# A change to a kernel

A Trainium2 kernel in raw Bass. Each change is traced through the code before it is run; then its result is given, and at the end why.

## The inputs

From the reference program:

~~~python
D_MODEL = 1024
BATCH = 1
SEQ = 256
DEPTH = 1
HG_HEADS = 8
HG_DK = 128
HG_DV = D_MODEL // HG_HEADS
HG_CHUNK = 32
NSA_HEADS = 8
NSA_GROUPS = 2
NSA_REP = NSA_HEADS // NSA_GROUPS
NSA_DK = 128
NSA_DV = 128
CMP_BLOCK = 32
CMP_STRIDE = 16
CMP_HIDDEN = 128
SLC_BLOCK = 64
SLC_TOPK = 16
WINDOW = 512
Q_BLOCK = 64
FORCE_SCORE = 1e4
REL_BUCKETS = 32
REL_MAX_DIST = 128
N_GROUPS = 4
EXP_PER_GROUP = 8
N_EXPERTS = N_GROUPS * EXP_PER_GROUP
TOPK_IN_GROUP = 2
D_EXPERT = D_MODEL // 2
MOE_BLOCK = 128
ALPHA = (2 * DEPTH) ** 0.25
BETA = (8 * DEPTH) ** -0.25
SPLITS = (HG_HEADS * HG_DK, HG_HEADS * HG_DK, HG_HEADS * HG_DV, HG_HEADS * HG_DV,
          NSA_HEADS * NSA_DK,
          NSA_GROUPS * NSA_DK, NSA_GROUPS * NSA_DV,
          NSA_GROUPS * NSA_DK, NSA_GROUPS * NSA_DV,
          NSA_GROUPS * NSA_DK, NSA_GROUPS * NSA_DV,
          3 * NSA_HEADS, D_MODEL, D_MODEL)
D_IN = sum(SPLITS)
N_MEM = 256
HEAD_DIM = 64
ATT_HEADS = 4
CONV_WIDTH = 384
def setup_inputs(seed=0):
    out = dict(first_inputs(seed))
    for name, value in second_inputs(seed + 1).items():
        if name != "x":
            out[name + "_2"] = value
    return out
def setup_inputs(seed=0):
    import zlib
    import numpy as np
    out = dict(_drawn_inputs(seed))
    spreads = {}
    factors = {'b_in': 4.49,
     'hg_lb_logits': 2.859,
     'hg_norm_w': 3.356,
     'cmp_pos_k': 8.0,
     'cmp_w1_k': 3.097,
     'cmp_b1_k': 64.0,
     'cmp_pos_v': 7.038,
     'cmp_b1_v': 8.0,
     'router_grp_b': 8.0,
     'router_exp_b': 3.375,
     'norm_mem_g_2': 8.0,
     'conv_b_2': 25.287,
     'conv_ln_b_2': 51.697,
     'k_k_2': 43.848,
     'lnx_g_2': 13.402,
     'lnx_b_2': 64.0,
     'conv_ln_g_2': 8.0,
     'k_a_2': 2.706,
     'norm_ffn_g_2': 6.839,
     'r_k_2': 2.795}
    for name, (base, spread) in spreads.items():
        noise = np.random.default_rng([zlib.crc32(name.encode()), seed]).standard_normal(out[name].shape)
        drawn = base * np.exp(spread * noise) if base else spread * noise
        out[name] = __import__('jax').numpy.asarray(drawn.astype(out[name].dtype))
    for name, factor in factors.items():
        out[name] = (out[name] * factor).astype(out[name].dtype)
    return out
~~~

## The kernel

This version passes the check below. Parts that the changes do not touch are left out, as marked.

~~~python
from contextlib import ExitStack
import numpy as np
import concourse.bass as bass
from concourse import mybir
F32 = mybir.dt.float32
ALU = mybir.AluOpType
ACT = mybir.ActivationFunctionType
AX = mybir.AxisListType
P = 128
D = 1024
KC = D // P
T = 256
# ... lines 13 to 18 left out
HEADS = 8
CHUNK = 32
# ... lines 21 to 23 left out
NBLK = 15
DECAY = 0.606531
def pack(parts):
    cols, at = {}, 0
    for k, v in parts.items():
        cols[k] = (at, v.shape[1])
        at += v.shape[1]
    return cols, np.concatenate([v.astype(np.float32) for v in parts.values()], 1)
def constants():
    t = np.arange(P)
    same = (t[:, None] // CHUNK) == (t[None, :] // CHUNK)
    return pack({
        "ident": np.eye(P),
        "upto": same & (t[:, None] <= t[None, :]),
        "scan": np.tile((np.arange(T) % CHUNK != 0), (P, 1)),
# ... lines 39 to 44 stand in the diff
def causal():
    q = np.arange(T).reshape(TT, P).T
    return np.where(q[:, :, None] >= np.arange(T)[None, None, :], 0.0, NEG).reshape(P, TT * T).astype(np.float32)
def buckets():
    n = np.maximum(255 - np.arange(2 * T), 0)
    nf = np.maximum(n, 1).astype(np.float32)
    large = 16 + (np.log(nf / np.float32(16)) / np.float32(np.log(8.0)) * np.float32(16)).astype(np.int32)
    bucket = np.where(n < 16, n, np.minimum(large, 31))
    one = np.zeros((32, 2 * T), np.float32)
    one[bucket, np.arange(2 * T)] = 1
    return one
def scan_masks():
    t = np.arange(P)
    i, j = t[:, None], t[None, :]
    same = i // CHUNK == j // CHUNK
    parts = {"bone": i // 64 == j // 64, "slot": np.tile(np.arange(CAP), (P, 1))}
    for d, late in enumerate((i > j, i < j)):
# ... lines 62 to 68 left out
    return pack(parts)
CST, CST_A = constants()
MSK, MSK_A = scan_masks()
MSK0 = MSK["strictT0"][0]
PER_D = MSK["strictT1"][0] - MSK0
UP0 = 4
VA = dict(b=0, mg=52, l0=68, l1=76, hgn=84, nmix=92, nmem=100, nffn=108)
# ... lines 76 to 85 stand in the diff
def build(nc, A, out, dumps=None, plan2=True):
    with ExitStack() as ctx:
        def sb(name, n):
            return ctx.enter_context(nc.sbuf_tensor(name, [P, n], F32))
        sems = {}
        def S(name):
            if name not in sems:
                sems[name] = ctx.enter_context(nc.semaphore(name))
            return sems[name]
        ring = sb("ring", RING * TILE)
        brow = sb("brow", 3 * 512)
        xs = sb("xs", 2048)
        hTs = sb("hTs", 2048)
        cst = sb("cst", CST_A.shape[1])
# ... lines 100 to 106 stand in the diff
        ps = ctx.enter_context(nc.psum_tensor("ps", [P, BANKS * 512], F32))
        relrow = nc.dram_tensor("relrow", (HEADS, P, 2 * T), F32, kind="Internal").ap()
        def C(name, rows=P):
            a, n = CST[name]
            return cst[0:rows, a:a + n]
        def arena(i, n=1):
            return AR[:, i * 2048:(i + n) * 2048]
        def v3(ap, b):
            return ap.rearrange("p (b c) -> p b c", b=b)
        def v4(ap, b, c):
            return ap.rearrange("p (b c d) -> p b c d", b=b, c=c)
        def col(stack, i):
            return colv[:, stack * 128 + i:stack * 128 + i + 1]
        def mid(ap, n):
            return ap.unsqueeze(1).to_broadcast([ap.shape[0], n, ap.shape[1]])
        def last(ap, n):
            return ap.unsqueeze(len(ap.shape)).to_broadcast(list(ap.shape) + [n])
        plan, at = {}, 0
        for name, n in PLAN1 + PLAN2:
            plan[name] = at
            at += n
        def J(name, i=0):
            return plan[name] + i
        def bank(j, n=512, rows=P):
            return ps[0:rows, (j % BANKS) * 512:(j % BANKS) * 512 + n]
        full = [S(f"bank{b}_full") for b in range(BANKS)]
        free = [S(f"bank{b}_free") for b in range(BANKS)]
        def is_full(eng, j):
            eng.wait_ge(full[j % BANKS], j // BANKS + 1)
        def is_out(eng, j):
            eng.wait_ge(free[j % BANKS], j // BANKS + 1)
        def all_out(eng, name, n):
            for i in range(n):
                is_out(eng, J(name, i))
        def frees(ins, j):
            return ins.then_inc(free[j % BANKS], 1)
        def kxn(src, c0, n=512):
            return src[:, c0:c0 + n].rearrange("(k p) n -> p k n", p=P)
        w = []
        wi, bi = A["w_in"], A["b_in"]
        for i in range(4):
            w.append(("ada", kxn(A["ada_w"], 512 * i), (8, 512), A["ada_b"][:, 512 * i:512 * i + 512]))
        for name, c0, n, biased in (("q", 0, 2, 0), ("f", 1024, 2, 0), ("v", 2048, 2, 1), ("g", 3072, 2, 1),
                                    ("nq", 4096, 2, 0), ("kvc", 5120, 1, 0), ("kvs", 5632, 1, 1),
                                    ("kvw", 6144, 1, 1)):
            for i in range(n):
                c = c0 + 512 * i
                w.append((name, kxn(wi, c), (8, 512), bi[:, c:c + 512] if biased else None))
        w.append(("gate", kxn(wi, 6656, 24), (8, 24), bi[:, 6656:6680]))
        for s in "kv":
            w.append(("cw1", A[f"cmp_w1_{s}"].rearrange("(i d) h -> d i h", d=P), (32, 128), None))
        w.append(("cw2", None, (2, 128), None))
        for c0 in (6680, 7192, 7704, 8216):
            w.append(("mg", kxn(wi, c0), (8, 512), None))
        for s in ("w_br_hg", "w_br_nsa"):
            for i in range(2):
# ... lines 163 to 170 stand in the diff
        R2 = len(w)
        w.append(("mem", None, (16, 256), None))
        for i in range(5):
            w.append(("in2", kxn(A["w_in_2"], 512 * i), (8, 512), None))
        w.append(("up2", None, (3, 384), None))
        for i in range(2):
            w.append(("wout2", kxn(A["w_out_2"], 512 * i), (8, 512), None))
        w.append(("router2", kxn(A["w_router_2"], 0, 16), (8, 16), None))
        N2 = len(w)
        def slot(n, shape):
            a, b = shape
            o = (n % RING) * TILE
            return ring[:, o:o + a * b].rearrange("p (a b) -> p a b", a=a)
        loaded = [S(f"slot{s}_loaded") for s in range(RING)]
        freed = [S(f"slot{s}_freed") for s in range(RING)]
# ... lines 186 to 191 left out
        biased = [i for i, t in enumerate(w) if t[3] is not None]
# ... lines 193 to 196 left out
        hT = v3(hTs[:], KC)
        ident = C("ident")
        stacks = v3(arena(8)[:, 0:512], 4)
        onehot = arena(9)[0:32, 0:512]
        relsb = arena(9)[0:HEADS, 512:1024]
        cbc = v3(arena(7)[:, 0:1024], 8)
        mod1 = v3(arena(5), 2)
        xn = v3(arena(6), TT)
        Q, F, L, B, E = (v3(arena(i), HEADS) for i in range(5))
        V, G = v3(arena(5), TT), v3(arena(6), TT)
        NQ = v3(arena(8), HEADS)
        kvc = v3(arena(9)[:, 0:1024], 4)
# ... lines 209 to 215 stand in the diff
        KE, KI, KT = F, E, v3(arena(2), TT)
        AT = arena(3).rearrange("p (u t) -> p u t", u=16)
        VM = arena(4).rearrange("p (b t c v) -> p b t c v", b=2, t=TT, c=NC4)
        SH = v4(arena(7), 2, 8)
        O = v4(arena(1), TT, HEADS)
        OHT = v3(arena(4), KC)
        neg = arena(3)[:, 0:512]
        BM = v4(arena(5, 2), HEADS, TT)
# ... lines 224 to 230 stand in the diff
        h2 = v3(arena(8), TT)
        rt = arena(4)
        WB = v3(arena(0, 4), NE1)
        silu = v3(arena(4)[:, 1024:2048], 4)
        hid = v4(arena(7), 2, 4)
        lnr2 = v3(arena(8), 2)
        gates = v3(st[:, 0:48], TT)
        dec = v3(st[:, 48:112], HEADS)
        bns = v4(st[:, 112:136], TT, 2)
        mv = v3(st[:, 136:140], TT)
        rstd = st[:, 140:142]
        rel = st[0:32, 142:150]
        ss = v3(st[:, 150:166], TT)
        nmx = v4(st[:, 166:178], 2, TT)
        sums = v4(st[:, 178:190], 2, TT)
        rs = v4(st[:, 190:202], 2, TT)
# ... lines 247 to 249 left out
        def prob(h, t, kind):
            p, n = probs(h), P * (t + 1)
            if kind == 0:
                return p[:, 768 + NBLK * t:768 + NBLK * t + NBLK]
# ... lines 254 to 260 left out
        def jO(h):
            return J("head", 3 * h + 4 if h < HEADS - 1 else 3 * h + 2)
        def jS(h, i):
            return J("nsa", i if h == 0 else 3 + 7 * (h - 1) + i)
        def jG(h):
            return J("nsa", 7 * h + 6 if h < HEADS - 1 else 7 * h + 3)
        def jT(h, i):
            return jG(h) + 1 + i
        ones_row = ident[0:1, 0:1].to_broadcast([1, P])
        def small(o, n):
            return v3(rt[:, 512 + o:512 + o + TT * n], TT)
        lg, oh4, el2, oh1, oh2, comb = (small(o, n) for o, n in ((0, 36), (72, 4), (80, 32), (144, 32), (208, 32), (272, 32)))
        rt_exp = small(336, 4)
        gmax, gkm, m1, m2, rt_d = (rt[:, 856 + 2 * i:858 + 2 * i] for i in range(5))
        combT = arena(4)[0:NE1, 0:256]
# ... lines 276 to 285 left out
        def all_out_heads(eng):
            for h in range(HEADS):
# ... lines 288 to 300 left out
        MIX = hT
# ... lines 302 to 321 left out
        decc = v3(st[:, 48:60], 3)
        shift0 = st[:, 60:72]
# ... lines 324 to 359 left out
        def _(sp):
            sp.dma_start(x, A["x"].rearrange("(t p) d -> p t d", p=P)).then_inc(S("x_loaded"), 16)
            def plain_tile(n):
# ... lines 363 to 372 left out
                elif name == "router":
                    sp.dma_start(dst[:, :, 0:4], kxn(A["router_grp_w"], 0, 4)).then_inc(arrive, 16)
                    sp.dma_start(dst[:, :, 4:36], kxn(A["router_exp_w"], 0, 32)).then_inc(arrive, 16)
                elif name == "mem":
                    sp.dma_start(dst[:, 0:8, :], kxn(A["w_mk_2"], 0, 256)).then_inc(arrive, 16)
                    sp.dma_start(dst[:, 8:16, :], kxn(A["w_mv_2"], 0, 256)).then_inc(arrive, 16)
# ... lines 379 to 419 left out
            def tile2(e, m, at):
# ... lines 421 to 423 left out
                sp.dma_start(slot(N2 + at, (4, 1024)), src).then_inc(loaded[(N2 + at) % RING], 16)
# ... lines 425 to 441 left out
        def _(pool):
# ... lines 443 to 447 left out
            def rows(name):
# ... lines 449 to 472 left out
                nc.gpsimd.tensor_tensor(dst, src, half, ALU.pow).then_inc(S("rstd_ready"), 1)
# ... lines 474 to 480 left out
            for h in range(HEADS):
                if h >= 2:
                    is_full(pool, jU(h - 2, 1))
                for t in range(TT):
                    nc.gpsimd.tensor_tensor(VM[:, h % 2, t], mid(V[:, t, h * P:(h + 1) * P], NC4),
                                            last(C("chunk"), P), ALU.mult).then_inc(S("vm_ready"), 1)
# ... lines 487 to 502 left out
            def gather1(turn, at):
# ... lines 504 to 506 left out
                cols = bass.ds(turn * CAP1 + CAP1 * at, CAP1) if late else slice(CAP1 * at, CAP1 * at + CAP1)
                nc.gpsimd.tensor_copy(xeb[at % 2], XE1[:, :, cols]).then_inc(S("xe1_ready"), 1)
# ... lines 509 to 527 left out
            for it, (d, t) in enumerate(ITS):
# ... lines 529 to 535 left out
                for lev, m in enumerate((1, 2, 4, 8, 16)):
                    for par in range(2):
# ... lines 538 to 545 left out
                        if lev == 0:
                            pool.wait_ge(S("aot_ready"), 10 * it + par + 1)
                            ptt(unit(1, par), unit(5, par), mid(ident, 3), ALU.add).then_inc(S("xt_first"), 1)
                for pc in range(3):
                    if pc:
                        is_full(pool, jI(it, "gj", 2 * pc - 1))
                    else:
# ... lines 553 to 556 left out
                        if it == 0:
                            all_out(pool, "vt", 2)
                    cm = last(C("chunk"), P)
# ... lines 560 to 562 left out
                    cm4 = C("chunk")
# ... lines 564 to 568 left out
                    ptt(DG[pc % 2], mid(ident, NC4), last(decc[:, pc, :], P), ALU.mult)\
# ... lines 570 to 573 left out
            all_out(pool, "xe", 8)
# ... lines 575 to 585 left out
        def _(act):
# ... lines 587 to 595 left out
            is_full(act, J("cols"))
            for i, r in enumerate(VROWS):
                ins = nc.scalar.copy(colv[:, i * 128:i * 128 + r], bank(J("cols"))[:, i * 128:i * 128 + r])
            frees(ins, J("cols"))
            is_out(act, J("cols"))
            is_full(act, J("rel"))
            frees(nc.scalar.copy(relsb, bank(J("rel"), rows=HEADS)), J("rel"))
            act.wait_ge(S("lb_logit"), 1)
            nc.scalar.activation(lb, lb, ACT.Sigmoid).then_inc(S("lb_sigmoid"), 1)
            for j in range(4):
                is_full(act, J("hT", j))
                frees(nc.scalar.copy(hT[:, 2 * j:2 * j + 2, :], v3(bank(J("hT", j)), 2)), J("hT", j))
            def pair(job, j, dst, func, stack_col):
                is_full(act, job)
                for i in range(2):
                    ins = nc.scalar.activation(dst[:, 2 * j + i, :], v3(bank(job), 2)[:, i, :], func,
                                               bias=col(0, stack_col + 2 * j + i))
                frees(ins, job)
# ... lines 614 to 626 left out
            for j in range(4):
                chunks("nq", j, NQ, ACT.Identity, 32)
            act.wait_ge(S("rel_stored"), 16)
            for j in range(2):
                chunks("kvc", j, kvc, ACT.Identity, 40)
# ... lines 632 to 634 left out
            chunks("ks", 0, ks, ACT.Identity, 44)
            for t in range(TT):
                is_full(act, J("vs", t))
                frees(nc.scalar.copy(VV[:, t, 0, :], bank(J("vs", t), 256)), J("vs", t))
            chunks("kw", 0, kw, ACT.Identity, 48)
            for t in range(TT):
                is_full(act, J("vw", t))
                frees(nc.scalar.copy(VV[:, t, 1, :], bank(J("vw", t), 256)), J("vw", t))
# ... lines 643 to 651 stand in the diff
            frees(nc.scalar.copy(kcmp, bank(J("kcmp"), 30)), J("kcmp"))
            is_full(act, J("vcmp"))
            frees(nc.scalar.copy(vcmp, v3(bank(J("vcmp"), 256, NBLK), 2)), J("vcmp"))
            for j in range(4):
                is_full(act, J("KT", j))
                if j == 0:
                    act.wait_ge(S("ke_ready"), 1)
                for t in range(TT):
                    ins = nc.scalar.copy(KT[:, t, 2 * j * P:(2 * j + 2) * P].rearrange("p (h n) -> p h n", h=2),
                                         v4(bank(J("KT", j)), 2, 2)[:, :, t, :])
                frees(ins, J("KT", j))
            for h in range(HEADS):
                is_full(act, jO(h))
                frees(nc.scalar.copy(O[:, :, h, :], v3(bank(jO(h), 256), TT)), jO(h))
# ... lines 666 to 679 left out
            def carry(h):
                j = jT(h, 0)
                is_full(act, j)
                nc.scalar.copy(arena(1)[:, (h % 2) * 1024:(h % 2) * 1024 + 256], bank(j, 256))
                frees(nc.scalar.copy(arena(1)[0:NBLK, (h % 2) * 1024 + 256:(h % 2) * 1024 + 512],
                                     ps[0:NBLK, (j % BANKS) * 512 + 256:(j % BANKS) * 512 + 512]), j)
                j = jT(h, 1)
                is_full(act, j)
                frees(nc.scalar.copy(arena(1)[:, (h % 2) * 1024 + 512:(h % 2) * 1024 + 1024], bank(j)), j)
                j = jT(h, 2)
                is_full(act, j)
                frees(nc.scalar.copy(ONT[:, h, :], bank(j, 256)), j)
            exps(0)
            for h in range(HEADS):
                if h + 1 < HEADS:
                    exps(h + 1)
                if h < 4:
                    pair(jG(h), h, mgh, ACT.Sigmoid, VA["mg"])
                else:
# ... lines 699 to 707 stand in the diff
            act.wait_ge(S("route_max"), 1)
            nc.scalar.activation(rt_exp, rt_exp, ACT.Exp).then_inc(S("route_exp"), 1)
            act.wait_ge(S("route_top"), 1)
            nc.scalar.activation(rt_d, rt_d, ACT.Exp).then_inc(S("route_exp"), 1)
            is_full(act, J("combT"))
            frees(nc.scalar.copy(combT, bank(J("combT"), T, NE1)), J("combT"))
            for i in range(16):
                is_full(act, J("comb", i))
                frees(nc.scalar.copy(WB[:, 2 * i:2 * i + 2, :], v3(bank(J("comb", i)), 2)), J("comb", i))
# ... lines 717 to 724 left out
            with act.If(fits > 0):
                with act.Fori(0, NE1 // 2) as i:
                    for m in range(2):
# ... lines 728 to 730 left out
                        nc.scalar.copy(HT2, ps[:, m * 512:m * 512 + 512]).then_inc(S("hidT1_ready"), 1)
                        act.wait_ge(S("down1_full"), i * 2 + (m + 1))
                        nc.scalar.copy(YE1[:, 0:512], ps[:, 1024:1536]).then_inc(S("ye10_ready"), 1)
# ... lines 734 to 744 left out
            frees(nc.scalar.copy(kmT, v3(bank(J("km")), 2)), J("km"))
            for t in range(TT):
                is_full(act, J("vm", t))
                frees(nc.scalar.copy(vm[:, t, :], bank(J("vm", t), 256)), J("vm", t))
            for j in range(4):
                is_full(act, J("h3T", j))
                for i in range(2):
                    ins = nc.scalar.activation(hT[:, 2 * j + i, :], v3(bank(J("h3T", j)), 2)[:, i, :], ACT.Copy,
# ... lines 753 to 755 left out
            for j in range(10):
                is_full(act, J("in2", j))
                b = v3(bank(J("in2", j)), 2)
                if j == 0:
                    ins = nc.scalar.copy(qa, b)
                elif j == 1:
                    ins = nc.scalar.copy(CA[:, 0:2, :], b)
                elif j == 2:
                    nc.scalar.copy(CA[:, 2, :], b[:, 0, :])
# ... lines 765 to 767 left out
                else:
                    ins = nc.scalar.copy(PR[:, 2 * j - 8:2 * j - 6, 1:257], b)
# ... lines 770 to 776 left out
            def mcarry(h):
                is_full(act, jM(f"T{h}"))
                frees(nc.scalar.copy(mprobT(h), v3(bank(jM(f"T{h}")), TT)), jM(f"T{h}"))
            def mout(i):
                is_full(act, jM(f"O{i}"))
                frees(nc.scalar.copy(MIX[:, i, :], bank(jM(f"O{i}"), 256)), jM(f"O{i}"))
# ... lines 783 to 820 left out
            for it, (d, t) in enumerate(ITS):
# ... lines 822 to 840 left out
                frees(nc.scalar.copy(RHS[:, :, 64:128], v3(bank(j, 384), 6)), j)
                for par in range(2):
                    j = jI(it, "wu", par)
                    is_full(act, j)
                    frees(nc.scalar.activation(WU[:, :, :, par, :],
                                               v4(bank(j, 384), 3, 2).rearrange("p a w n -> p w a n"), ACT.Copy,
# ... lines 847 to 856 left out
            for j in range(4):
                is_full(act, J("h4T", j))
                for i in range(2):
                    ins = nc.scalar.activation(hT[:, 2 * j + i, :], v3(bank(J("h4T", j)), 2)[:, i, :], ACT.Copy,
# ... lines 861 to 865 left out
            frees(nc.scalar.copy(work, bank(J("affT"), T, NE2)), J("affT"))
# ... lines 867 to 870 left out
            with act.Fori(0, NE2 // 4) as i:
                for j in range(4):
# ... lines 873 to 876 left out
                    nc.scalar.copy(HT2, ps[:, (j % 2) * 512:(j % 2) * 512 + 512]).then_inc(S("hidT_ready"), 1)
                    act.wait_ge(S("down2_tiles"), i * 8 + (2 * j + 2))
                    nc.scalar.copy(YE[:, 0:512], ps[:, 1024:1536]).then_inc(S("ye0_ready"), 1)
        @block.tensor
        def _(pe):
            turn = [0]
            def job(name, i=0):
                return start(J(name, i))
# ... lines 885 to 890 left out
            def fills(ins, j):
                ins.then_inc(full[j % BANKS], 1)
# ... lines 893 to 905 left out
            def mm(o, lhsT, rhs, start=True, stop=True):
                return nc.tensor.matmul(o, lhsT, rhs, start=start, stop=stop)
            def chunk_pair(name, i, wt, c0, src):
                products(job(name, i), wt, c0, src)
            def products(j, wt, c0, src):
                for c in range(2):
                    for k in range(KC):
                        ins = mm(bank(j)[:, c * 256:c * 256 + 256], wt[:, k, c0 + c * P:c0 + (c + 1) * P],
                                 src[:, k, :], k == 0, k == KC - 1)
                fills(ins, j)
            def token_half(name, i, wt, c0, n, src, t, bias=None, o=None, j=None):
                j = job(name, i) if j is None else j
                o = bank(j, n) if o is None else o
                if bias is not None:
                    mm(o, ones_row, bias, True, False)
                for k in range(KC):
                    ins = mm(o, src[:, k, t * P:(t + 1) * P], wt[:, k, c0:c0 + n], bias is None and k == 0, k == KC - 1)
                return ins, j
            def transposes(name, src):
                for j in range(4):
                    b = job(name, j)
                    for c in range(2):
                        for t in range(TT):
                            k = 2 * j + c
                            ins = nc.tensor.transpose(bank(b)[:, c * 256 + t * P:c * 256 + (t + 1) * P],
# ... lines 931 to 944 stand in the diff
                j = job(name, i)
                mm(bank(j), ones_row, brow_at(n)[1], True, False)
                for k in range(KC):
                    ins = mm(bank(j), c[:, k, :], slot(n, (8, 512))[:, k, :], False, k == KC - 1)
                fills(ins, j)
# ... lines 950 to 955 stand in the diff
            for name in ("q", "f"):
                for i in range(2):
                    n = tile(name)
                    for c in range(2):
                        chunk_pair(name, 2 * i + c, slot(n, (8, 512)), 256 * c, hT)
                    done_with(n)
            for name in ("v", "g"):
                for i in range(2):
                    n = tile(name)
                    for t in range(TT):
                        ins, j = token_half(name, 2 * i + t, slot(n, (8, 512)), 0, 512, hT, t, brow_at(n)[1])
                        fills(ins, j)
                    done_with(n)
            for i in range(2):
                n = tile("nq")
                for c in range(2):
                    chunk_pair("nq", 2 * i + c, slot(n, (8, 512)), 256 * c, hT)
                done_with(n)
            n = tile("kvc")
            for c in range(2):
                chunk_pair("kvc", c, slot(n, (8, 512)), 256 * c, hT)
            done_with(n)
            for s in "sw":
                n = tile("kv" + s)
                chunk_pair("k" + s, 0, slot(n, (8, 512)), 0, hT)
                for t in range(TT):
                    ins, j = token_half("v" + s, t, slot(n, (8, 512)), 256, 256, hT, t, brow_at(n)[1][:, 256:512])
                    fills(ins, j)
                done_with(n)
            n = tile("gate")
            j = job("gate")
            for t in range(TT):
                ins, _ = token_half("gate", 0, slot(n, (8, 24)), 0, 24, hT, t, brow_at(n)[1][:, 0:24],
                                    bank(j)[:, 24 * t:24 * t + 24], j)
            fills(ins, j)
            done_with(n)
# ... lines 992 to 1003 stand in the diff
            fills(mm(bank(j, 30), slot(n, (2, 128))[:, 0, :], h1[:, 0, :]), j)
            is_out(pe, J("hid", 1))
            j = job("vcmp")
            for g in range(2):
                ins = mm(bank(j, rows=NBLK)[:, g * P:(g + 1) * P], h1[:, 1, g * NBLK:(g + 1) * NBLK],
                         slot(n, (2, 128))[:, 1, :])
# ... lines 1010 to 1012 left out
            for jj in range(4):
                j = job("KT", jj)
                for c in range(2):
                    for t in range(TT):
                        ins = nc.tensor.transpose(v4(bank(j), 2, 2)[:, c, t, :],
                                                  KE[:, 2 * jj + c, t * P:(t + 1) * P], ident)
                fills(ins, j)
            for jj in range(4):
                j = job("att", jj)
                for c in range(2):
                    for t in range(TT):
                        h = 2 * jj + c
                        ins = mm(v4(bank(j), 2, 2)[:, c, t, :], KI[:, h, t * P:(t + 1) * P], Q[:, h, t * P:(t + 1) * P])
                fills(ins, j)
            def updates(h):
                pe.wait_ge(S("vm_ready"), 2 * (h + 1))
                if h == 0:
                    all_out(pe, "KT", 4)
                for t in range(TT):
                    j = start(jU(h, t))
                    fills(mm(bank(j), KT[:, t, h * P:(h + 1) * P], VM[:, h % 2, t].rearrange("p c v -> p (c v)")), j)
# ... lines 1034 to 1049 left out
            for h in range(HEADS):
                if h + 1 < HEADS:
# ... lines 1052 to 1055 left out
            def scores(h):
                g = h // 4
                j = start(jS(h, 0))
                for t in range(TT):
                    ins = mm(bank(j)[:, NBLK * t:NBLK * t + NBLK], NQ[:, h, t * P:(t + 1) * P],
                             kcmp[:, g * NBLK:(g + 1) * NBLK])
                fills(ins, j)
                for t in range(TT):
                    j = start(jS(h, 1 + t))
                    n = P * (t + 1)
                    for i, k in enumerate((ks, kw)):
                        ins = mm(bank(j)[:, i * n:(i + 1) * n], NQ[:, h, t * P:(t + 1) * P], k[:, g, 0:n])
                    fills(ins, j)
            def weigh(h):
# ... lines 1070 to 1072 left out
                for i, p in enumerate((prob(h, 0, 1), prob(h, 0, 2), prob(h, 0, 0), prob(h, 1, 0))):
                    n = p.shape[1]
                    ins = nc.tensor.transpose(bank(j, rows=n)[:, i * P:(i + 1) * P], p, ident)
                fills(ins, j)
                j = start(jT(h, 1))
                for i in range(4):
                    p = prob(h, 1, 1 + i // 2)[:, (i % 2) * P:(i % 2 + 1) * P]
                    ins = nc.tensor.transpose(bank(j)[:, i * P:(i + 1) * P], p, ident)
# ... lines 1081 to 1084 left out
                vs = [[VV[:, s, k, g * P:(g + 1) * P] for s in range(TT)] for k in range(2)]
                parts = [[(vs[0][0], probT(h, 0)), (vs[1][0], probT(h, 1)),
                          (vcmp[:, g, :], probT(h, 2)[0:NBLK, :])],
                         [(vs[0][0], probT(h, 4)), (vs[0][1], probT(h, 5)), (vs[1][0], probT(h, 6)),
                          (vs[1][1], probT(h, 7)), (vcmp[:, g, :], probT(h, 3)[0:NBLK, :])]]
                for t in range(TT):
                    for i, (a, b) in enumerate(parts[t]):
                        ins = mm(bank(j)[:, t * P:(t + 1) * P], a, b, i == 0, i == len(parts[t]) - 1)
                fills(ins, j)
            all_out(pe, "nq", 4)
            is_out(pe, J("ks"))
            is_out(pe, J("kw"))
            is_out(pe, J("kcmp"))
            is_out(pe, J("vcmp"))
            all_out(pe, "vs", 2)
            all_out(pe, "vw", 2)
            scores(0)
            for h in range(HEADS):
                if h + 1 < HEADS:
# ... lines 1104 to 1106 left out
                products(start(jG(h)), slot(n, (8, 512)), 256 * (h % 2), hT)
                if h % 2 == 1:
                    done_with(n)
                weigh(h)
            all_out(pe, "OHT", 4)
            is_out(pe, jT(HEADS - 1, 2))
            for i in range(4):
                n = tile("br")
                for c in range(2):
# ... lines 1116 to 1123 stand in the diff
                for t in range(TT):
# ... lines 1125 to 1130 stand in the diff
            n = tile("router")
            j = job("route")
            for t in range(TT):
                ins, _ = token_half("route", 0, slot(n, (8, 36)), 0, 36, hT, t, None, bank(j)[:, 36 * t:36 * t + 36], j)
            fills(ins, j)
            done_with(n)
            pe.wait_ge(S("comb_ready"), 1)
            j = job("combT")
            for t in range(TT):
                ins = nc.tensor.transpose(bank(j, rows=NE1)[:, t * P:(t + 1) * P], comb[:, t, :], ident)
            fills(ins, j)
            pe.wait_ge(S("place_ready"), 1)
            j = job("rankT1")
            for t in range(TT):
                nc.tensor.transpose(bank(j)[:, NE1 * t:NE1 * t + NE1], chosen[:, t * P:(t + 1) * P], ident[0:NE1, 0:NE1])
            fills(nc.tensor.transpose(bank(j, rows=1)[:, 64:64 + NE1], place[:, T - 1:T], ident[0:NE1, 0:NE1]), j)
            fits = is_compact(pe)
            is_out(pe, J("combT"))
            back = turn[0]
            with pe.If(fits > 0):
                for i in range(16):
                    j = job("comb", i)
                    for t in range(TT):
                        ins = mm(bank(j), h2[:, t, (i // 2) * P:(i // 2 + 1) * P],
# ... lines 1155 to 1157 left out
            with pe.If(fits < 1):
                for i in range(16):
                    j = job("comb", i)
                    for k in range(2):
                        e = 2 * i + k
                        ins = mm(bank(j)[:, k * 256:k * 256 + 256], ident[0:NE1, e:e + 1].to_broadcast([NE1, P]), combT)
# ... lines 1164 to 1171 left out
            def up(turn, at, pos):
                a, b = slot(N1 + pos, (8, 512)), slot(N1 + pos + 1, (8, 512))
# ... lines 1174 to 1177 left out
                for f in range(4):
                    if late or at > 0:
                        pe.wait_ge(S("hid_ready"), turn * 4 + (4 * (at - 1) + f + 1))
                    for half, wt in enumerate((a, b)):
                        for k in range(KC):
                            ins = mm(ps[:, f * 512 + half * 256:f * 512 + half * 256 + 256],
                                     wt[:, k, f * P:(f + 1) * P], hT[:, k, :], k == 0, k == KC - 1)
                    ins.then_inc(S("up_full"), 1)
            def down(turn, at, pos):
                wt = slot(N1 + pos, (4, 1024))
# ... lines 1188 to 1190 left out
                for f in range(4):
                    pe.wait_ge(S("hid_ready"), turn * 4 + (4 * at + f + 1))
                    for t in range(TT):
                        for half in range(2):
                            b = 4 + 2 * t + half
                            ins = nc.tensor.matmul(ps[:, b * 512:b * 512 + 512],
                                                   hid[:, at % 2, f, t * P:(t + 1) * P],
# ... lines 1198 to 1203 left out
            def up_compact(turn, at, pos):
                pe.wait_ge(S("xe1_ready"), turn + (at + 1))
                wt = []
                for m in range(2):
                    arrived1(turn, pos + m)
                    wt.append(slot(N1 + pos + m, (8, 512)))
                for k in range(4):
                    for q in range(4):
                        kk = 4 * (q // 2) + k
                        ins = mm(ps[32 * q:32 * q + 32, (at % 2) * 512:(at % 2) * 512 + 512], xeb[at % 2][:, kk, :],
                                 wt[q % 2][:, kk, :], k == 0, k == 3)
                ins.then_inc(S("up_full"), 4)
            def down_compact(turn, at, pos):
# ... lines 1217 to 1219 left out
                for t in range(TT):
                    nc.tensor.transpose(u[:, 256 + t * P:256 + (t + 1) * P], gateR[:, t].rearrange("p a n -> p (a n)"),
                                        ident)
# ... lines 1223 to 1483 left out
            with pe.Fori(0, NE2 // 4) as i:
                for m in range(4):
# ... lines 1486 to 1501 left out
                    for t in range(TT):
                        nc.tensor.transpose(u[:, 256 + t * P:256 + (t + 1) * P], gateR[:, t].rearrange("p a n -> p (a n)"),
                                            ident)
                    for c in range(4):
                        ins = nc.tensor.transpose(u[:, 64 * c:64 * c + 64], hid2[:, c * P:(c + 1) * P], ident[0:64, 0:64])
                    ins.then_inc(S("turned2"), 1)
                    pe.wait_ge(S("hidT_ready"), i * 4 + (m + 1))
                    for part in range(2):
                        n = N2 + 6 * m + 4 + part
                        pe.wait_ge(loaded[n % RING], i * 64 + load_count(n))
                        for half in range(2):
                            for q in range(4):
                                ins = mm(ps[32 * q:32 * q + 32, 1024 + 512 * half:1536 + 512 * half],
                                         HT2[:, 64 * q + 32 * part:64 * q + 32 * part + 32],
                                         slot(n, (4, 1024))[:, q, half * 512:half * 512 + 512], part == 0, part == 1)
# ... lines 1517 to 1525 left out
            nc.tensor.matmul(ps[0:1, 0:1], ident[0:1, 0:1], ident[0:1, 0:1], start=True, stop=True)\
                .then_inc(S("comb2_done"), 1)
        @block.vector
        def _(dve):
# ... lines 1530 to 1567 left out
            say(cp(cbc, last(ccol[:, 0:8], P)), "cbc_ready")
            is_out(dve, J("cols"))
            say(tt(lb, colv[:, VA["l0"]:VA["l0"] + 8], colv[:, VA["l1"]:VA["l1"] + 8], ALU.subtract), "lb_logit")
# ... lines 1571 to 1574 left out
            for i in range(4):
                j = J("mod", i)
# ... lines 1577 to 1581 left out
            all_out(dve, "f", 4)
            for h in range(HEADS):
# ... lines 1584 to 1586 left out
                j = J("v", i)
                is_full(dve, j)
                frees(cp(V[:, i % 2, (i // 2) * 512:(i // 2) * 512 + 512], bank(j)), j)
            dve.wait_ge(S("log_ready"), 1)
            ins = ts(F[:], F[:], -1.0, 1.0, ALU.mult, ALU.add)
            for h in range(HEADS):
                ins = nc.vector.tensor_tensor_scan(B[:, h, :], C("scan"), L[:, h, :], 0.0, ALU.mult, ALU.add)
# ... lines 1594 to 1603 stand in the diff
            tt(Q[:], Q[:], L[:], ALU.mult)
            cp(dec, L[:, :, CHUNK - 1::CHUNK])
            link(tt(KI[:], F[:], E[:], ALU.mult))
            say(tt(KE.rearrange("p h (c j) -> p (h c) j", j=CHUNK), KI.rearrange("p h (c j) -> p (h c) j", j=CHUNK),
                   last(st[:, 48:112], CHUNK), ALU.mult), "ke_ready")
            for i in range(4):
                j = J("att", i)
                is_full(dve, j)
                frees(tt(AT[:, 4 * i:4 * i + 4, :], v3(bank(j), 4), mid(C("upto"), 4), ALU.mult), j)
            is_full(dve, J("vcmp"))
            for h in range(HEADS):
# ... lines 1615 to 1637 left out
            all_out(dve, "g", 4)
            link(tt(arena(3), Of, Of, ALU.mult))
            link(nc.vector.tensor_reduce(ss[:], v4(arena(3), TT, HEADS), AX.X, ALU.add))
            rsqrt(ts(st[:, 150:166], st[:, 150:166], 1.0 / P, 1e-6, ALU.mult, ALU.add))
            link(tt(arena(1).rearrange("p (u v) -> p u v", v=P), arena(1).rearrange("p (u v) -> p u v", v=P),
                    last(st[:, 150:166], P), ALU.mult))
            say(tt(Of, Of, arena(6), ALU.mult), "heads_normed")
            is_out(dve, J("gate"))
            link(tt(gates[:, :, 0::3], gates[:, :, 0::3], last(C("seen"), HEADS), ALU.mult))
            dve.wait_ge(S("bias_loaded"), 48)
            link(tt(BM.rearrange("p h t k -> p h (t k)"), BM.rearrange("p h t k -> p h (t k)"), mid(neg, HEADS), ALU.add))
            SC = P ** -0.5
            def softmax_in(h):
# ... lines 1651 to 1654 left out
                for t in range(TT):
                    ins = stt(prob(h, t, 0), bank(j)[:, NBLK * t:NBLK * t + NBLK], SC, BM[:, h, t, 31::16],
# ... lines 1657 to 1677 left out
            for h in range(HEADS):
                if h + 1 < HEADS:
                    softmax_in(h + 1)
                softmax_out(h)
            is_full(dve, jT(HEADS - 1, 2))
            say(cp(cbc2, last(ccol[:, 0:8], P)), "cbc_ready")
            for h in range(HEADS):
                is_out(dve, jG(h))
            for i in range(4):
                j = J("br", i)
                is_full(dve, j)
                carried(tt(MT[:, 2 * i:2 * i + 2, :], mgh[:, 2 * i:2 * i + 2, :], v3(bank(j), 2), ALU.mult), j)
            for i in range(4):
                j = J("br", 4 + i)
# ... lines 1692 to 1698 stand in the diff
                if j is None:
                    link(ins)
                else:
                    carried(ins, j)
                link(stt(x[:, t, c], x[:, t, c], ALPHA, tmp, ALU.mult, ALU.add))
            for i in range(4):
                is_full(dve, J("y", i))
                residual(J("y", i), 0, i % 2, i // 2, bank(J("y", i)))
            layer_norm(x, x)
# ... lines 1708 to 1713 stand in the diff
            j = J("route")
            is_full(dve, j)
            dve.wait_ge(S("router_bias_loaded"), 32)
            carried(tt(lg, v3(bank(j, 72), TT), mid(rbias[:], TT), ALU.add), j)
            gl, el = lg[:, :, 0:4], lg[:, :, 4:36]
            link(nc.vector.tensor_reduce(gmax, gl, AX.X, ALU.max))
            link(tt(oh4, gl, last(gmax, 4), ALU.is_equal))
            link(tt(oh4, oh4, mid(C("gkey"), TT), ALU.mult))
            link(nc.vector.tensor_reduce(gkm, oh4, AX.X, ALU.max))
            link(tt(oh4, mid(C("gkey"), TT), last(gkm, 4), ALU.is_equal))
            say(tt(rt_exp, gl, last(gmax, 4), ALU.subtract), "route_max")
            link(ts(oh4, oh4, -2 * NEG, NEG, ALU.mult, ALU.add))
            for t in range(TT):
                ins = tt(v3(el2[:, t, :], 4), v3(el[:, t, :], 4), last(oh4[:, t, :], 8), ALU.min)
            link(ins)
            for n, (m, oh) in enumerate(((m1, oh1), (m2, oh2))):
                link(nc.vector.tensor_reduce(m, el2, AX.X, ALU.max))
                link(tt(oh, el2, last(m, NE1), ALU.is_equal))
                link(tt(oh, oh, mid(C("ekey"), TT), ALU.mult))
                link(nc.vector.tensor_reduce(gkm, oh, AX.X, ALU.max))
                link(tt(oh, mid(C("ekey"), TT), last(gkm, NE1), ALU.is_equal))
# ... lines 1735 to 1743 left out
            link(tt(oh1, oh1, last(gmax, NE1), ALU.mult))
            link(tt(oh2, oh2, last(rt_d, NE1), ALU.mult))
            say(tt(comb, oh1, oh2, ALU.add), "comb_ready")
            say(nc.vector.memset(brow[0:1, 0:512], 0.0), "zeros_ready")
            is_out(dve, J("combT"))
            nc.vector.memset(ones1, 1.0)
            link(ts(chosen, combT, 0.0, None, ALU.is_gt))
# ... lines 1751 to 1753 left out
            j = J("rankT1")
            is_full(dve, j)
            link(nc.vector.tensor_reduce(most, bank(j, rows=1)[:, 64:64 + NE1], AX.X, ALU.max))
            ts(compact[0:1, 0:1], most, float(CAP1), None, ALU.is_le)
            carried(ts(rank1, v3(bank(j, 64), TT), -1.0, float(NE1), ALU.mult, ALU.add), j)
            for t in range(TT):
                ins = tt(v3(onep1[:, t, :], NE1), last(rank1[:, t, :], CAP1), mid(C("ekey"), NE1), ALU.is_equal)
            link(ins)
            for t in range(TT):
                ins = tt(v3(gatep1[:, t, :], NE1), v3(onep1[:, t, :], NE1), last(comb[:, t, :], CAP1), ALU.mult)
            say(ins, "spread_ready")
            fits = dve.value_load(compact[0:1, 0:1], min_val=0, max_val=1)
            all_out(dve, "comb", 16)
            def hidden(turn, at):
                late = not isinstance(turn, int)
                wb = WB[:, turn + at, :]
                for f in range(4):
# ... lines 1771 to 1773 left out
                    tt(hid[:, at % 2, f, :], silu[:, f, :], wb, ALU.mult).then_inc(S("hid_step"), 1)
                    dve.wait_ge(S("hid_step"), turn * 4 + (4 * at + f + 1))
                    tt(hid[:, at % 2, f, :], hid[:, at % 2, f, :], ps[:, f * 512 + 256:f * 512 + 512], ALU.mult)\
# ... lines 1777 to 2094 left out
    arrays, A = {}, {}
# ... lines 2096 to 2101 left out
        A[name] = nc.dram_tensor(f"in_{name}", a.shape, _mybir.dt.from_np(a.dtype), kind="ExternalInput").ap()
# ... lines 2103 to 2106 left out
~~~

## The check

Each version is built for the chip and then run in the instruction-level simulator with its race detector on. The run must end, and the outputs must be finite and agree with the reference within bounds. A version can fail by a data race, a semaphore race, a deadlock, NaN or inf, wrong values, a read of memory that it has not written, or a refusal by the build. The simulator fills memory that was never written with NaN and refuses most reads of bytes that still belong to an earlier tile.

## Change 1, to the kernel above

~~~diff
--- before.py
+++ after.py
@@ -39,6 +39,7 @@
         "seen": (t[:, None] + P * np.arange(TT)[None, :]) >= 31,
         "chunk": t[:, None] // CHUNK == np.arange(NC4)[None, :],
         "mhalf": np.full((P, 1), -0.5),
+        "fold": (t[:, None] % 32 == np.arange(30)[None, :]),
         "gkey": np.tile(4 - np.arange(4), (P, 1)),
         "ekey": np.tile(NE1 - np.arange(NE1), (P, 1)),
     })
@@ -76,10 +77,10 @@
 VB = dict(mu0=0, mu1=12, w0=24, a0=30, kk=36, ka=39, rk=42, lxg=45, lxb=48, cb=51, cg=54, cbb=57, b1k=60, b1v=61)
 VROWS = (116, 62, 93, 64)
 N_VEC = 23
-PLAN1 = [("cols", 1), ("rel", 1), ("mod", 4), ("hT", 4), ("q", 4), ("f", 4), ("v", 4), ("g", 4), ("nq", 4),
-         ("kvc", 2), ("ks", 1), ("vs", 2), ("kw", 1), ("vw", 2), ("gate", 1), ("hid", 2), ("kcmp", 1), ("vcmp", 1),
+PLAN1 = [("mod", 4), ("cols", 1), ("rel", 1), ("hT", 4), ("q", 4), ("f", 4), ("v", 4), ("g", 4), ("nq", 4),
+         ("kvc", 2), ("ks", 1), ("vs", 2), ("kw", 1), ("vw", 2), ("gate", 1), ("part", 2), ("hid", 2), ("kcmp", 1), ("vcmp", 1),
          ("KT", 4), ("att", 4), ("head", 3 * HEADS), ("OHT", 4), ("nsa", 7 * HEADS), ("br", 8),
-         ("mod2", 8), ("y", 4), ("h2T", 4), ("route", 1), ("combT", 1), ("rankT1", 1), ("comb", 16)]
+         ("g1", 2), ("y", 4), ("mod2", 6), ("h2T", 4), ("route", 1), ("combT", 1), ("rankT1", 1), ("comb", 16)]
 PLAN2 = [("memT", 4), ("km", 1), ("vm", 2), ("h3T", 4), ("in2", 10), ("matt", 10), ("w0", 2), ("w1", 2), ("gg", 2),
          ("a0", 2), ("a1", 2), ("kks", 2), ("bon", 2), ("vt", 2), ("scan", 4 * 54), ("cmean", 1),
          ("gn1", 2), ("cvar", 1), ("gn2", 2), ("y2", 4), ("h4T", 4), ("aff", 1), ("affT", 1), ("rankT", 1), ("xe", 8)]
@@ -100,7 +101,7 @@
         colv = sb("colv", 512)
         AR = sb("arena", 10 * 2048)
         vv = sb("vv", 1024)
-        st = sb("stats", 330)
+        st = sb("stats", 240)
         rbias = sb("rbias", 36)
         compact = ctx.enter_context(nc.sbuf_tensor("compact", [P, 1], mybir.dt.int32))
         ccol = sb("ccol", 24)
@@ -163,8 +164,9 @@
                 w.append(("br", kxn(A[s], 512 * i), (8, 512), None))
         for i in range(4, 12):
             w.append(("ada", kxn(A["ada_w"], 512 * i), (8, 512), A["ada_b"][:, 512 * i:512 * i + 512]))
-        for i in range(2):
-            w.append(("wout", kxn(A["w_out"], 512 * i), (8, 512), None))
+            if i == 5:
+                for c in range(2):
+                    w.append(("wout", kxn(A["w_out"], 512 * c), (8, 512), None))
         w.append(("router", None, (8, 36), None))
         N1 = len(w)
         w += [("moe1", None, None, None)] * (3 * NE1)
@@ -209,7 +211,8 @@
         ks = v3(arena(9)[:, 1024:1536], 2)
         kw = v3(arena(9)[:, 1536:2048], 2)
         VV = v4(vv[:], TT, 2)
-        blocks = [arena(7)[:, 0:960], arena(7)[:, 1024:1984]]
+        blocks = [arena(7)[:, 0:962], arena(7)[:, 1024:1986]]
+        hpart = v3(arena(9)[:, 384:640], 2)
         h1 = v3(arena(9)[:, 0:60], 2)
         kcmp = arena(9)[:, 64:94]
         vcmp = v3(arena(9)[0:NBLK, 128:384], 2)
@@ -224,7 +227,7 @@
         ONT = v3(arena(2), KC)
         mgh, mgn = v3(arena(3), KC), v3(arena(7), KC)
         MT = v3(arena(0), KC)
-        cbc2 = v3(arena(8)[:, 0:1024], 8)
+        cbc2 = v3(arena(9)[:, 0:1024], 8)
         mod2 = v3(arena(5, 2), 4)
         lnr = v3(arena(1), 2)
         tmp = arena(4)[:, 0:512]
@@ -643,9 +646,12 @@
             is_full(act, J("gate"))
             frees(nc.scalar.activation(gates, v3(bank(J("gate"), 48), TT), ACT.Sigmoid), J("gate"))
             for i in range(2):
+                is_full(act, J("part", i))
+                if i == 0:
+                    is_full(act, J("part", 1))
+                frees(nc.scalar.copy(hpart[:, i, :], bank(J("part", i), P)), J("part", i))
+            for i in range(2):
                 is_full(act, J("hid", i))
-                if i == 0:
-                    is_full(act, J("hid", 1))
                 frees(nc.scalar.activation(h1[:, i, :], bank(J("hid", i), 30), ACT.Silu, bias=col(1, VB["b1k"] + i)),
                       J("hid", i))
             is_full(act, J("kcmp"))
@@ -699,9 +705,9 @@
                     pair(jG(h), h - 4, mgn, ACT.Sigmoid, VA["mg"] + 8)
                 carry(h)
             for i in range(8):
-                is_full(act, J("mod2", i))
-                frees(nc.scalar.copy(mod2[:, i // 2, (i % 2) * 512:(i % 2) * 512 + 512], bank(J("mod2", i))),
-                      J("mod2", i))
+                j = J("g1", i) if i < 2 else J("mod2", i - 2)
+                is_full(act, j)
+                frees(nc.scalar.copy(mod2[:, i // 2, (i % 2) * 512:(i % 2) * 512 + 512], bank(j)), j)
             for j in range(4):
                 is_full(act, J("h2T", j))
                 frees(nc.scalar.copy(hT[:, 2 * j:2 * j + 2, :], v3(bank(J("h2T", j)), 2)), J("h2T", j))
@@ -931,14 +937,6 @@
                                                       src[:, t, k * P:(k + 1) * P], ident)
                     fills(ins, b)
             pe.wait_ge(S("constants_loaded"), 16)
-            pe.wait_ge(S("vectors_loaded"), 16 * N_VEC)
-            j = job("cols")
-            for i, r in enumerate(VROWS):
-                ins = nc.tensor.transpose(bank(j)[:, i * P:i * P + r], stacks[0:r, i, :], ident[0:r, 0:r])
-            fills(ins, j)
-            pe.wait_ge(S("rel_loaded"), 32)
-            j = job("rel")
-            fills(mm(bank(j, rows=HEADS), rel, onehot), j)
             pe.wait_ge(S("cbc_ready"), 1)
             def modulation(name, i, c):
                 n = tile("ada")
@@ -950,6 +948,14 @@
                 done_with(n)
             for i in range(4):
                 modulation("mod", i, cbc)
+            pe.wait_ge(S("vectors_loaded"), 16 * N_VEC)
+            j = job("cols")
+            for i, r in enumerate(VROWS):
+                ins = nc.tensor.transpose(bank(j)[:, i * P:i * P + r], stacks[0:r, i, :], ident[0:r, 0:r])
+            fills(ins, j)
+            pe.wait_ge(S("rel_loaded"), 32)
+            j = job("rel")
+            fills(mm(bank(j, rows=HEADS), rel, onehot), j)
             pe.wait_ge(S("h_ready"), 1)
             transposes("hT", xn)
             all_out(pe, "hT", 4)
@@ -992,12 +998,17 @@
             for i in range(2):
                 n = tile("cw1")
                 pe.wait_ge(S("blocks_ready"), i + 1)
-                j = job("hid", i)
-                b = v3(blocks[i], 32)
+                j = job("part", i)
                 for p in range(32):
-                    ins = mm(bank(j, 30), slot(n, (32, 128))[:, p, :], b[:, p, :], p == 0, p == 31)
+                    q = p % 4
+                    ins = mm(bank(j, P)[32 * q:32 * q + 32, :], blocks[i][:, 30 * p:30 * p + 32],
+                             slot(n, (32, 128))[:, p, :], p < 4, p >= 28)
                 fills(ins, j)
                 done_with(n)
+            for i in range(2):
+                is_out(pe, J("part", i))
+                j = job("hid", i)
+                fills(mm(bank(j, 30), hpart[:, i, :], C("fold")), j)
             n = tile("cw2")
             is_out(pe, J("hid", 0))
             j = job("kcmp")
@@ -1116,8 +1127,8 @@
                     chunk_pair("br", 2 * i + c, slot(n, (8, 512)), 256 * c, OHT if i < 2 else ONT)
                 done_with(n)
             pe.wait_ge(S("cbc_ready"), 2)
-            for i in range(8):
-                modulation("mod2", i, cbc2)
+            for i in range(2):
+                modulation("g1", i, cbc2)
             pe.wait_ge(S("merged_ready"), 1)
             for i in range(2):
                 n = tile("wout")
@@ -1125,6 +1136,8 @@
                     ins, j = token_half("y", 2 * i + t, slot(n, (8, 512)), 0, 512, MT, t)
                     fills(ins, j)
                 done_with(n)
+            for i in range(6):
+                modulation("mod2", i, cbc2)
             pe.wait_ge(S("h2_ready"), 1)
             transposes("h2T", h2)
             all_out(pe, "h2T", 4)
@@ -1594,10 +1607,11 @@
             say(ins, "cumsum_ready")
             all_out(dve, "kvc", 2)
             for i in range(2):
+                nc.vector.memset(blocks[i][:, 960:962], 0.0)
                 for g in range(2):
                     src = kvc[:, 2 * i + g, :]
                     src = bass.AP(src.tensor, src.offset, [src.ap[0], [1, 32], [16, NBLK]])
-                    ins = tt(v4(blocks[i], 32, 2)[:, :, g, :], src, last(colv[:, 384 + 32 * i:416 + 32 * i], NBLK), ALU.add)
+                    ins = tt(v4(blocks[i][:, 0:960], 32, 2)[:, :, g, :], src, last(colv[:, 384 + 32 * i:416 + 32 * i], NBLK), ALU.add)
                 say(ins, "blocks_ready")
             dve.wait_ge(S("exp_ready"), 2)
             all_out(dve, "q", 4)
@@ -1692,7 +1706,7 @@
                 is_full(dve, j)
                 carried(tt(mgn[:, 2 * i:2 * i + 2, :], mgn[:, 2 * i:2 * i + 2, :], v3(bank(j), 2), ALU.mult), j)
             say(tt(MT[:], MT[:], mgn[:], ALU.add), "merged_ready")
-            all_out(dve, "mod2", 8)
+            all_out(dve, "g1", 2)
             def residual(j, gate, t, half, src):
                 c = slice(half * 512, half * 512 + 512)
                 ins = stt(tmp, mod2[:, gate, c], 1.0, src, ALU.add, ALU.mult)
@@ -1708,6 +1722,7 @@
             dve.wait_ge(S("ln1_loaded"), 32)
             affine(x, lnr[:, 0, :], lnr[:, 1, :], "x1_ready")
             layer_norm(h2, x)
+            all_out(dve, "mod2", 6)
             for t in range(TT):
                 link(stt(h2[:, t, :], mod2[:, 2, :], 1.0, h2[:, t, :], ALU.add, ALU.mult))
             say(tt(h2[:], h2[:], mid(mod2[:, 1, :], TT), ALU.add), "h2_ready")
~~~

### Trace

1. The hunks, in order.
- `constants()` gains `"fold"`, a 128x30 block of `cst`.
- `PLAN1` puts `mod` before `cols` and `rel`, adds `part` (2), and splits `mod2` (8) into `g1` (2), then `y`, then `mod2` (6).
- `stats` shrinks from 330 to 240 columns.
- The weight list puts both `wout` tiles after ada 5.
- `blocks` grow by 2 columns each. `hpart` is new at arena 9, columns 384:640.
- `cbc2` moves from arena 8 to arena 9, 0:1024.
- ScalarE gains two `part` copies, loses the `hid` 1 guard, and its mod2 loop takes `g1` first.
- TensorE moves `cols`/`rel` after `mod`, rewrites the cw1 product, and orders `g1`, `y`, `mod2`.
- VectorE gains a memset of the two extra columns, waits for `g1` alone before the residual, and waits for `mod2` before using its shift and scale.

2. Plan against issue order. TensorE now issues mod 0-3, cols, rel, hT. The plan gives 0-3, 4, 5, 6-9, so they agree. Later TensorE issues gate, part 0, part 1, hid 0, hid 1, kcmp, vcmp, and the plan has the same order. At the tail it is br, g1, y, mod2, h2T, again as planned. `J` and the bank counters are computed from the plan, so the total going from 178 to 180 moves banks and counts together. The body of `start` is left out.

3. Can the early reorder deadlock? ScalarE does `is_full(act, J("cols"))`, and VectorE waits `is_out(dve, J("cols"))` before taking `mod`. TensorE needs only `constants_loaded`, `cbc_ready`, weights and bias rows for the four mod jobs. VectorE issues `say(cp(cbc, ...), "cbc_ready")` before its cols wait. The mod jobs fill four banks, and cols and rel use two more, so six are held at most. hT 0 and 1 would be jobs 6 and 7, and hT 2 (job 8) needs mod 0 out. That follows `is_out cols`, which ScalarE meets. No cycle is visible. Whether a DMA queue waits for the rel result before loading the third or fourth ada tile, or the fourth bias row, lies in left-out lines.

4. Early data. `stacks` is arena 8 and `onehot` is in arena 9. Does anything overwrite them before the later reads? NQ goes to arena 8 after `nq` products, and kvc goes to arena 9 after ScalarE's earlier `is_full(act, J("rel"))` and `rel_stored`. TensorE issues both readers before those products. The delay is harmless.

5. The blocks. The layout is 32 positions x 2 groups x 15, which is 960. The operand `blocks[i][:, 30 * p:30 * p + 32]` covers 0:32 at p=0, 480:512 at p=16, and 930:962 at p=31. So p=31 reads columns 960 and 961, which `nc.vector.memset(blocks[i][:, 960:962], 0.0)` writes. For other p the two surplus columns belong to position p+1 and are finite. Is the memset covered by `blocks_ready`? The increment sits on the last add, which comes later on VectorE; the Trainium skill's VectorE page says the queue is strict FIFO and a next op does not start until the pipe empties. The memset touches none of the adds' bytes, so it has landed.
Arena 7, 0:962 lies on `cbc`. VectorE has seen every mod bank full before this point, so TensorE's reads of cbc are finished. Block 1 ends at 1986, inside 2048.

6. The product. The stationary operand is 128x32 and the moving one is `slot[:, p, :]`, 128x128. The output is rows 32q to 32q+32 of the bank, 128 columns. That is four column tiles at legal starts 0, 32, 64, 96. `start` is p<4, once per q, and `stop` is p>=28. Would the four open groups in one bank clear each other? The Trainium skill's PSUM page says the clear covers the bank times the quadrants written, and each group owns one quadrant. All have K=128, so there is one row tile, and different column tiles may share a bank. The increment is on p=31, and matmuls complete in order.

7. The fold. Row 32q+m of `hpart` holds, for m<30, the partial of column m=(g,n) over positions p with p%4=q. `fold` is 1 where t%32 equals the column. The product `hpart[:, i, :]` transposed with fold gives [hidden 128, 30], summed over four q. Rows m=30 and 31 match no column, and their finite surplus is multiplied by zero. This equals the old sum up to rounding. `fold` travels in `CST_A`, which `cst` holds, and TensorE waits `constants_loaded`.

8. `hpart` against kvc. Columns 384:640 overlap kvc blocks 1 and 2, which VectorE reads while forming blocks. ScalarE at i=0 waits for `part` 0 and 1 to be full. `part` 1 follows `blocks_ready` 2, which follows the last kvc read, so the overwrite is ordered. h1 (0:60) is written after that, so losing the old hid 1 guard is covered. vcmp ends at 384, kcmp at 94 and ks starts at 1024, so there is no overlap with `hpart`. TensorE reads it only after `is_out(pe, J("part", i))`. The copy of 128 rows reads only written PSUM, as all four quadrants were filled.

9. Tail order. Weights run ada 4, ada 5, wout, wout, ada 6 to 11, and TensorE takes g1 x2, wout x2, mod2 x6. ScalarE's i=0,1 fill `mod2[:, 0]`, and i=2..7 fill slots 1 to 3. `residual(..., 0, ...)` needs slot 0 only, and `all_out(dve, "g1", 2)` covers it. Slots 1 and 2 are first read after `all_out(dve, "mod2", 6)`.
For banks, count br 0-7, g1 8-9, y 10-13, mod2 14-19. mod2 0 waits on br 6, mod2 2 on g1 0, and mod2 4 and 5 on y 0 and 1. VectorE frees the y jobs after `g1` alone. Nothing in that chain waits on mod2, so there is no cycle.

10. `cbc2` now lives while VectorE runs `layer_norm(h2, x)` into arena 8. In arena 8 that would race with TensorE, but arena 9 avoids it. What does arena 9 hold when cbc2 is written? It holds kcmp, vcmp, hpart and h1. VectorE waits `is_full(dve, jT(HEADS - 1, 2))`, the last product reading vcmp, and earlier TensorE reads precede it. ks and kw lie above 1024. Later users of arena 9 are in left-out lines; VectorE's mod2 wait precedes the routing it issues.

11. `stats` at 240. The highest printed slice is `st[:, 190:202]`, and decc and shift0 are lower. Lines 247 to 249 and 303 to 359 are left out and may hold others. Space shrinks by 360 bytes against 120 added per partition, so no overflow arises.

12. Nothing printed gives a fault. The riskiest new access is the ScalarE write of `hpart` over kvc, closed by `is_full(act, J("part", 1))`. The remaining doubts are a `stats` slice past 240 and a DMA queue order in unseen lines. The forecast is a pass.

Verdict before the run: it passes the check (chance of passing: 82 in 100).

### Result

The version passed the check.

## Why change 1 passed

A near version failed with a data race:

~~~text
RaceCondition: Single-core race (core 0)
WRITE(arena) without proper synchronization with prior op READ(arena) which is PE instruction #1137, but this WRITE is only synchronized with PE instructions through #1126.
Prior Instruction I-3140 :  PE Matmult out=[dt.float32@ps_set:[[4096, 128], [1, 512]]] in=[dt.float32@ring_set+16384:[[24576, 128], [1, 512]], dt.float32@arena_set+16384:[[20480, 128], [1, 128]]] start_tensor_calc=False stop_tensor_calc=False tile_size=(128, 128) tile_position=(0, 0) 
[cut]
~~~

From that version to this one:

~~~diff
--- before.py
+++ after.py
@@ -228,5 +228,5 @@
         mgh, mgn = v3(arena(3), KC), v3(arena(7), KC)
         MT = v3(arena(0), KC)
-        cbc2 = v3(arena(8)[:, 0:1024], 8)
+        cbc2 = v3(arena(9)[:, 0:1024], 8)
         mod2 = v3(arena(5, 2), 4)
         lnr = v3(arena(1), 2)
~~~

The change lets TensorE run the six `mod2` jobs after `y`, while VectorE already does the residual and `layer_norm(h2, x)`. VectorE waits only `all_out(dve, "g1", 2)` first and `all_out(dve, "mod2", 6)` after the norm. `h2` is `v3(arena(8), TT)`, so the broadcast conditioning that the `mod2` matmuls read must not lie there. The line `cbc2 = v3(arena(9)[:, 0:1024], 8)` puts it elsewhere.

The near version kept `arena(8)`. Its message names a read at `arena_set+16384`, and 8 x 2048 = 16384, with a 128-column operand against 512 ring columns: the k=0 matmul of a `modulation`. The plan gives `y` jobs 147 to 150 and `mod2` 151 to 156. The output is in bank 0, so it is job 152, `mod2` 1. Each modulation has nine matmuls, so #1137 is its second one if #1126 is the last `y` matmul, which fits VectorE waiting on `y`. The message does not name the writer; it is likely VectorE's `layer_norm` into `h2`.

The rule comes from the code and the message: a write must be ordered after all earlier reads of its bytes. In the original kernel `all_out(dve, "mod2", 8)` before the residual protected `arena(8)`.

The trace in hindsight. The forecast was right. Steps 9 and 10 decided it, and step 10 named the near version's fault.

Step 5 does not support its "so it has landed": the Trainium skill's VectorE page calls the drain "a start-to-start gap, **not** a data-visibility fence". That the memset completes before the later add's increment was not shown by the drain; the simulator reported no race there, and the chip is not run. That page also says that an op that is not held starts earlier, and the strict FIFO which step 5 credits to it is stated on the PSUM page instead. Step 11 misstates an omitted range: lines 302 to 321 and 324 to 359 are left out, and the two between are printed.

Steps 3, 5 (every `mod` bank seen full), 10 and 11 rested partly on left-out lines. The pass settles for the simulator the doubts about DMA queue order and a `stats` slice past 240.

To carry over. When a wait for a group of jobs is split so that later jobs overlap other engines' work, list every buffer those jobs still read and check that nothing issued before the delayed wait writes it.
